# A change to a kernel

A Trainium2 kernel in Tile. Each change is traced through the code before it is run; then its result is given, and at the end why.

## The inputs

From the reference program:

~~~python
D_MODEL = 1024
BATCH = 1
SEQ = 1024
DEPTH = 1
ATT_GROUPS = ((128, 1), (512, 4), (2048, 16))
ATT_HEADS_PER_GROUP = 8
ATT_HEAD_DIM = 64
N_ATT_HEADS = len(ATT_GROUPS) * ATT_HEADS_PER_GROUP
ATT_QKV = N_ATT_HEADS * ATT_HEAD_DIM
ATT_WIDTH = ATT_HEADS_PER_GROUP * ATT_HEAD_DIM
ALIBI_MAX_EXP = 8.0
NEG_INF = -1e30
HGRN_EXPAND = 128
HGRN_HEADS = D_MODEL // HGRN_EXPAND
HGRN_KEY = HGRN_EXPAND
HGRN_VAL = D_MODEL // HGRN_HEADS
HGRN_FDIM = HGRN_HEADS * HGRN_KEY
HGRN_WIDTH = HGRN_HEADS * HGRN_VAL
HGRN_CHUNK = 64
D_FF = ((8 * D_MODEL + 3 * 256 - 1) // (3 * 256)) * 256
DEEPNORM_ALPHA = (2.0 * DEPTH) ** 0.25
DEEPNORM_BETA = (8.0 * DEPTH) ** -0.25
LN_EPS = 1e-5
RMS_EPS = 1e-6
IN_SPLITS = (ATT_QKV, ATT_QKV, ATT_QKV,
             HGRN_FDIM, HGRN_FDIM, HGRN_FDIM,
             HGRN_WIDTH, HGRN_WIDTH,
             D_MODEL, D_MODEL)
IN_COL_SCALE = (1.0, 1.0, DEEPNORM_BETA, 1.0, 1.0, 1.0, DEEPNORM_BETA, 1.0, 1.0, 1.0)
def setup_inputs(seed: int = 0) -> dict:
    key = jax.random.key(seed)
    ks = jax.random.split(key, 20)
    f32 = jnp.float32
    def nrm(k, shape, scale):
        return jax.random.normal(k, shape, f32) * scale
    x = nrm(ks[0], (BATCH, SEQ, D_MODEL), 1.0)
    ln_in_g = 1.0 + nrm(ks[1], (D_MODEL,), 0.02)
    ln_in_b = nrm(ks[2], (D_MODEL,), 0.02)
    piece_keys = jax.random.split(ks[3], len(IN_SPLITS))
    w_in = jnp.concatenate(
        [nrm(pk, (DEPTH, D_MODEL, c), (D_MODEL ** -0.5) * sc)
         for pk, c, sc in zip(piece_keys, IN_SPLITS, IN_COL_SCALE)], axis=-1)
    hgrn_lb = nrm(ks[4], (2, DEPTH + 1, HGRN_FDIM), 0.1)
    hgrn_norm_g = 1.0 + nrm(ks[5], (DEPTH, HGRN_VAL), 0.02)
    w_att_up = nrm(ks[6], (DEPTH, ATT_WIDTH, D_MODEL), ATT_WIDTH ** -0.5)
    w_hgrn_up = nrm(ks[7], (DEPTH, HGRN_WIDTH, D_MODEL), HGRN_WIDTH ** -0.5)
    w_o = nrm(ks[8], (DEPTH, D_MODEL, D_MODEL), (D_MODEL ** -0.5) * DEEPNORM_BETA)
    ln1_g = 1.0 + nrm(ks[9], (DEPTH, D_MODEL), 0.02)
    ln1_b = nrm(ks[10], (DEPTH, D_MODEL), 0.02)
    w_ffn_in = nrm(ks[11], (DEPTH, D_MODEL, 2 * D_FF), (D_MODEL ** -0.5) * DEEPNORM_BETA)
    w_ffn_out = nrm(ks[12], (DEPTH, D_FF, D_MODEL), (D_FF ** -0.5) * DEEPNORM_BETA)
    ln2_g = 1.0 + nrm(ks[13], (DEPTH, D_MODEL), 0.02)
    ln2_b = nrm(ks[14], (DEPTH, D_MODEL), 0.02)
    return {"x": x, "ln_in_g": ln_in_g, "ln_in_b": ln_in_b, "w_in": w_in,
            "hgrn_lb": hgrn_lb, "hgrn_norm_g": hgrn_norm_g,
            "w_att_up": w_att_up, "w_hgrn_up": w_hgrn_up, "w_o": w_o,
            "ln1_g": ln1_g, "ln1_b": ln1_b, "w_ffn_in": w_ffn_in, "w_ffn_out": w_ffn_out,
            "ln2_g": ln2_g, "ln2_b": ln2_b}
def setup_inputs(seed=0):
    import zlib
    import numpy as np
    out = dict(_drawn_inputs(seed))
    spreads = {}
    factors = {'hgrn_lb': 8.0,
     'hgrn_norm_g': 23.431,
     'ln1_g': 7.75,
     'ln1_b': 7.914,
     'ln2_g': 20.715,
     'ln2_b': 21.707,
     'w_att_up': 4.952}
    for name, (base, spread) in spreads.items():
        noise = np.random.default_rng([zlib.crc32(name.encode()), seed]).standard_normal(out[name].shape)
        drawn = base * np.exp(spread * noise) if base else spread * noise
        out[name] = __import__('jax').numpy.asarray(drawn.astype(out[name].dtype))
    for name, factor in factors.items():
        out[name] = (out[name] * factor).astype(out[name].dtype)
    return out
~~~

## The kernel

This version passes the check below. Parts that the changes do not touch are left out, as marked.

~~~python
import math
from contextlib import ExitStack
import numpy as np
import concourse.bass as bass
import concourse.tile as tile
from concourse import mybir
from concourse._compat import with_exitstack
F32 = mybir.dt.float32
F32R = mybir.dt.float32r
I32 = mybir.dt.int32
AF = mybir.ActivationFunctionType
OP = mybir.AluOpType
AX = mybir.AxisListType
PSUM = bass.MemoryType.PSUM
DRAM = bass.MemoryType.DRAM
D = 1024
T = 1024
KT = D // 128
HALF = 512
# ... lines 20 to 23 left out
LN_EPS = 1e-5
# ... lines 25 to 32 left out
def make_tables():
    p = np.arange(128)
    ident = np.eye(128, dtype=np.float32)
    parts = [ident]
    for tau in range(4):
        t = np.zeros((128, 128), np.float32)
        src = 32 * ((p // 4) % 4) + (8 * tau - 4 + p // 16) % 32
        t[src, p] = 1.0
        parts.append(t)
    i, u = p // 32, p % 32
    m = np.zeros((128, 8, 4, 2), np.float32)
    for tt in range(8):
        tok = (128 * tt - 64 + p) % T
        m[p, tt, tok % 4, tok // 512] = 1.0
    parts.append(m.reshape(128, 64))
    c = np.arange(256)
    rel = 64 + p[:, None] - c[None]
    parts.append(np.where(np.abs(rel) <= 64, -np.abs(rel), NEG).astype(np.float32))
    c = np.arange(192)
    for h in range(2):
        s = 128 * h + 4 * u + i
        rel = s[:, None] - (c[None] + 64 * h)
        parts.append(np.where(np.abs(rel) <= 64, -4 * np.abs(rel), NEG).astype(np.float32))
    c = np.arange(128)
    for h in range(2):
        e, il = i // 2, i % 2
        rel = 32 * h + u[:, None] - (c % 64)[None]
        same = il[:, None] == (c // 64)[None]
        parts.append(np.where(same, -16 * np.abs(rel), NEG).astype(np.float32))
    half = p // 64
# ... lines 63 to 69 stand in the diff
    evac_ahead = 1000
    def __init__(self, ctx, tc, x, ln_in_g, ln_in_b, w_in, hgrn_lb, hgrn_norm_g, w_att_up, w_hgrn_up,
                 w_o, ln1_g, ln1_b, w_ffn_in, w_ffn_out, ln2_g, ln2_b, tabs, out, dbg=None):
        self.tc, self.nc, self.ctx = tc, tc.nc, ctx
        self.x = x[0]
        self.ln = {"in": (ln_in_g, ln_in_b), "1": (ln1_g[0], ln1_b[0]), "2": (ln2_g[0], ln2_b[0])}
        self.w_in, self.lbw, self.ng = w_in[0], hgrn_lb, hgrn_norm_g[0]
        self.wa, self.wr, self.wo = w_att_up[0], w_hgrn_up[0], w_o[0]
        self.wfi, self.wfo, self.tabs, self.out = w_ffn_in[0], w_ffn_out[0], tabs, out[0]
# ... lines 79 to 83 left out
        self.cst = ctx.enter_context(tc.tile_pool(name="cst", bufs=1))
        self.tiny = ctx.enter_context(tc.tile_pool(name="tiny", bufs=1))
        self.pad(self.cst, CST_PAD)
        self.wpool = self.pool("wp", "right")
        self.wp = self.wpool.__enter__()
        dram = ctx.enter_context(tc.tile_pool(name="dram", bufs=1, space=DRAM))
        def scratch(name, n):
            if name in self.dbg:
                return [self.dbg[name][i] for i in range(n)]
            return [dram.tile([128, 1024], F32, name=f"{name}{i}") for i in range(n)]
# ... lines 94 to 100 stand in the diff
                     for h in range(8)]
        self.at_d = [{(k, g): dram.tile([128, T], F32, name=f"at{j}{k}{g}") for k in "qkv" for g in range(3)}
                     for j in range(4)]
        self.td = [dram.tile([128, 4, HALF], F32, name=f"td{i}") for i in range(3)]
        self.gd = {p: dram.tile([128, NF // 2, HALF], F32, name=f"gd{p}") for p in range(1, 8)}
        self.consts()
    def pad(self, pool, n):
        if n:
            self.nc.gpsimd.memset(pool.tile([128, n // 4], F32, name=f"pad{n}"), 0.0)
    def ps_pj(self, i=None):
        if i is None:
            self.npj += 1
            i = self.npj
        return self.psum.tile([128, HALF], F32, tag=f"pj{i % 4}", name="pj", bufs=1)
    def ps_sd(self):
        return self.psum.tile([128, HALF], F32, tag="sd", name="sd", bufs=4)
    def consts(self):
        nc, cst = self.nc, self.cst
        tb = cst.tile([128, 384], F32, name="tabs_sb")
        nc.scalar.dma_start(tb[:, 0:128], self.tabs[:, 0:128])
        def rest():
            nc.scalar.dma_start(tb[:, 128:192], self.tabs[:, 640:704])
            nc.scalar.dma_start(tb[:, 192:384], self.tabs[:, 1600:TABW])
        self.rest = rest
        o = 0
        def take(n):
            nonlocal o
            v = tb[:, o:o + n]
            o += n
            return v
        self.ident = take(128)
# ... lines 132 to 155 stand in the diff
        return t
    def stats(self, pool, y, tag):
        nc = self.nc
        st = self.tiny.tile([128, 2, 6], F32, name=f"bn{tag}", tag="bnst", bufs=3)
        for j in range(2):
            nc.vector.bn_stats(st[:, j, :], y[:, HALF * j:HALF * (j + 1)])
        mv = self.tiny.tile([128, 4], F32, name=f"mv{tag}", tag="bnmv", bufs=3)
        self.rstd(mv, st)
        return mv
    def rstd(self, mv, st):
        nc = self.nc
        nc.vector.bn_aggr(mv[:, 0:2], st)
        nc.vector.tensor_scalar(mv[:, 2:3], mv[:, 1:2], LN_EPS, None, op0=OP.add)
        nc.gpsimd.tensor_tensor(mv[:, 2:3], mv[:, 2:3], self.mhalf[:, 0:1], OP.pow)
    def split(self, hi, lo, src, eng_hi="act", eng_lo="pool", key=None):
        nc = self.nc
        if eng_hi == "act":
            nc.scalar.copy(hi, src)
        else:
            nc.vector.tensor_copy(hi, src)
        e = nc.gpsimd if eng_lo == "pool" else nc.vector
        ins = e.tensor_sub(lo, src, hi.bitcast(F32))
        if key:
            self.ordered(key, ins)
    def ordered(self, key, ins):
        last = self.issued.get(key)
        if last is not None:
            self.tc.add_manual_dep(ins.ins, last, mybir.DependencyInfo(
                mybir.DependencyClass.NoSync, mybir.DependencyReason.DATA), reason=f"order of {key}")
        self.issued[key] = ins.ins.name
        return ins
    def queued(self, dst, src):
        self.ordered("loads", self.nc.sync.dma_start(dst, src))
# ... lines 189 to 191 left out
    def weights(self, w, r0, nk, c0, pool=None, bufs=2):
# ... lines 193 to 196 left out
        for k0 in range(0, nk, 4):
            hi, lo = self.granules(pool)
            self.split(hi, lo, raw[:, k0:k0 + 4, :])
            out += [(hi[:, k, :], lo[:, k, :]) for k in range(4)]
        return out
    def mm3(self, ps, whi, wlo, xhi, xlo, first, last, **kw):
        nc = self.nc
        nc.tensor.matmul(ps, whi, xhi, start=first, stop=False, **kw)
        nc.tensor.matmul(ps, whi, xlo, start=False, stop=False, **kw)
        nc.tensor.matmul(ps, wlo, xhi, start=False, stop=last, **kw)
    def project(self, w, nk, c0, xhi, xlo, evac):
        self.project_many([(w, nk, c0, evac, self.weights(w, 0, nk, c0))], xhi, xlo)
    def project_many(self, jobs, xhi, xlo):
        for h in range(2):
            s = slice(HALF * h, HALF * (h + 1))
            for _, nk, _, evac, ws in jobs:
                ps = self.ps_pj()
                for k, (hi, lo) in enumerate(ws):
                    self.mm3(ps, hi, lo, xhi[:, k, s], xlo[:, k, s], k == 0, k == nk - 1)
                with self.tc.high_priority(offset=self.evac_ahead):
                    evac(h, ps)
    def normalise(self, pool, y, x, mv):
        nc = self.nc
        nc.vector.scalar_tensor_tensor(mv[:, 3:4], mv[:, 0:1], -1.0, mv[:, 2:3], op0=OP.mult, op1=OP.mult)
        nc.scalar.activation(y, x, AF.Identity, bias=mv[:, 3:4], scale=mv[:, 2:3])
    def transposed(self, pool, n, q, g, b, v=None, bufs=2, on_act=(1, 3, 6)):
        nc = self.nc
        ps = self.ps_sd()
        for k in range(4):
            nc.tensor.transpose(ps[:, 128 * k:128 * (k + 1)], n[:, 128 * (4 * q + k):128 * (4 * q + k + 1)],
                                self.ident)
        if v is None:
            v = pool.tile([128, 4, 128], F32, name="tsv", tag="tsv", bufs=bufs)
        for k in range(4):
            kk = 4 * q + k
            p = ps[:, 128 * k:128 * (k + 1)]
            if kk in on_act:
                nc.scalar.activation(v[:, k, :], p, AF.Identity, bias=b[:, kk:kk + 1], scale=g[:, kk:kk + 1])
# ... lines 235 to 303 stand in the diff
            yield
    @staticmethod
    def order_src(ps, g, kind):
        if g == 0:
            return ps
        if g == 1 and kind != "q":
            return ps.rearrange("p (s r) -> p r s", r=4)
        return ps.rearrange("p (u i r) -> p r i u", i=4, r=4)
    @staticmethod
# ... lines 313 to 318 left out
    def plain(self, dst, g=0, kind="v"):
        nc = self.nc
        def evac(l, ps, add):
            t = self.evh()
            o, s = self.order_dst(t, g, kind), self.order_src(ps, g, kind)
            if add is None:
                nc.scalar.copy(o, s)
            else:
                nc.vector.tensor_tensor(o, self.order_src(add, g, kind), s, OP.add)
            nc.sync.dma_start(dst[:, HALF * l:HALF * (l + 1)], t)
        return evac
    def tanhs(self, dst):
        nc = self.nc
        def evac(l, ps, add):
            t = self.evh()
            if add is not None:
                nc.vector.tensor_add(t, add, ps)
            nc.scalar.activation(t, ps if add is None else t, AF.Tanh, scale=0.5)
            nc.sync.dma_start(dst[:, HALF * l:HALF * (l + 1)], t)
        return evac
    def silu2(self, dst):
        nc = self.nc
        def evac(l, ps, add):
            t, x = self.evh(), ps
            if add is not None:
                x = add
                nc.vector.tensor_add(x, add, ps)
            nc.scalar.activation(t, x, AF.Tanh, scale=0.5)
            nc.vector.scalar_tensor_tensor(t, t, 1.0, x, op0=OP.add, op1=OP.mult)
            nc.sync.dma_start(dst[:, HALF * l:HALF * (l + 1)], t)
        return evac
    def tiles(self):
        out, units = [], []
        for i in range(4):
            for h in (2 * i, 2 * i + 1):
                d = self.hg_d[h]
                for n, col, f in (("t0", HF, self.tanhs), ("t1", HB, self.tanhs), ("q", HQ, self.silu2),
                                  ("v", HI, self.plain), ("g", HG, self.silu2)):
                    out.append((col + 128 * h, f(d[n])))
                units.append((len(out), h, self.hgrn_pre, self.hgrn_side))
            for g in (1, 2, 0):
                for kind, off in (("q", AQ), ("k", AK), ("v", AV)):
                    out.append((off + 512 * g + 128 * i, self.plain(self.at_d[i][kind, g], g, kind)))
                if g == 2:
                    units.append((len(out), i, self.att_pre, self.att_far))
            units.append((len(out), i, self.near_pre, self.att_near))
        for i in range(16):
# ... lines 366 to 386 stand in the diff
            n, g, p = seq[i]
            a = A[g]
            with early(n):
                if p == 6:
                    a["s1"] = self.blk.tile([128, 4, 128], F32, name="ws1", tag=f"s1{g}", bufs=1)
                    nc.vector.tensor_add(a["s1"], a["a21"], a["a22"])
                    nc.gpsimd.tensor_sub(a["a21"], a["a11"], a["a21"])
                    nc.vector.tensor_sub(a["a11"], a["s1"], a["a11"])
                    a["s3"], a["s2"] = a["a21"], a["a11"]
                elif p == 3:
                    nc.vector.tensor_sub(a["a12"], a["a12"], a["s2"])
                    a["s4"] = a["a12"]
        def prep(i):
# ... lines 400 to 412 stand in the diff
            return t
# ... lines 414 to 430 stand in the diff
            for k in range(4):
                self.mm3(ps, hi[:, k, :], lo[:, k, :], xhi[:, k, :], xlo[:, k, :], p in (1, 2, 5) and k == 0, k == 3,
                         skip_group_check=True)
            pair = [f for _, f in tiles[4 * n + 2 * g:4 * n + 2 * g + 2]]
            with tc.high_priority(offset=self.evac_ahead):
                if p in (1, 6):
                    s["u"] = keep(ps, f"k1{g}")
                elif p == 5:
                    s["m5"] = keep(ps, f"k5{g}")
# ... lines 440 to 447 left out
            yield 4 * n + 2 * g + 2 if p == 4 else 0
# ... lines 449 to 459 left out
    def half3(self, name):
        return self.half(name).rearrange("p (k c) -> p k c", k=4)
    def fetch(self, n, name, src, halves=False):
        t = self.slot(n, name)
        if halves:
            for h in range(2):
                self.nc.sync.dma_start(t.rearrange("p (r h x) -> p h r x", r=4, h=2)[:, h],
                                       src[:, HALF * h:HALF * (h + 1)].rearrange("p (r x) -> p r x", r=4))
        else:
            self.nc.sync.dma_start(t, src)
        return t
    def turned(self, dst, cols):
        nc = self.nc
        for b in range(2):
            ps = self.ps_sd()
            for k in range(4):
                nc.tensor.transpose(ps[:, 128 * k:128 * (k + 1)], cols(4 * b + k), self.ident)
            nc.scalar.copy(dst[:, 4 * b:4 * b + 4, :], ps.rearrange("p (k d) -> p k d", k=4))
        return dst
    def att_small(self, n, w=8):
        return self.smt.tile([128, 2, w], F32, name=n, tag=n, bufs=1)
    def ttr(self, o, ps, bi, m):
        self.nc.vector.tensor_tensor_reduce(o, ps, bi, 1.0, -3e38, OP.add, OP.max, m)
    def att_bias(self, j, g):
        c0, c1 = ((0, 256), (256, 640), (640, 896))[g]
        n, two = c1 - c0, [self.half("bias") for _ in range(2 if g == 1 else 1)]
        out = [two[hd][:, 0:n] if g == 1 else two[0][:, n * hd:n * hd + n] for hd in range(2)]
        for hd, t in enumerate(out):
            self.nc.sync.dma_start(t, self.tabs[:, 704 + c0:704 + c1])
            self.nc.gpsimd.tensor_scalar(t, t, 8.0 * SLOPES[8 * g + 2 * j + hd], None, op0=OP.mult)
# ... lines 490 to 495 left out
    HD = (slice(0, 64), slice(64, 128))
    FAR = [(s, 128, s, 0) for s in (2, 3, 4, 5, 8)] + [(2, 640, 5, 640), (3, 640, 8, 640), (4, 640, 9, 0)]
# ... lines 498 to 500 left out
    def att_far(self, j, qk):
        nc, ident, HD, d = self.nc, self.ident, self.HD, self.at_d[j]
# ... lines 503 to 507 left out
        bias, bias2 = self.att_bias(j, 1), self.att_bias(j, 2)
        tiles = {n: self.slot(n, "pf") for n in (2, 3, 4, 5, 8)}
        tiles[9] = self.smt.tile([128, 256], F32, name="pf", tag="pf", bufs=1)
        nc.gpsimd.memset(LB, 0.0)
        def P1(r, hd):
            s, o = self.FAR[2 * r + hd][:2]
            return tiles[s][:, o:o + 384]
        def P2(r, hd):
            s1, _, s, o = self.FAR[2 * r + hd]
            if s1 != s:
                return tiles[s][:, o:o + 256].rearrange("p (e c) -> p e c", e=2)
            return tiles[s][:, 0:1024].rearrange("p (e c) -> p e c", e=2)[:, :, 0:128]
        yield 2
        for r in range(4):
            pss = [self.ps_sd() for _ in range(2)]
            for h in range(2):
                for hd, ps in enumerate(pss):
# ... lines 525 to 550 left out
        for r in range(4):
            for hd in range(2):
                s1, _, s2, _ = self.FAR[2 * r + hd]
# ... lines 554 to 597 left out
        O = [self.ps_sd(), self.ps_sd()]
# ... lines 599 to 615 left out
        OL = self.slot(7, "ol")
        for h in range(2):
            dst = OL[:, HALF * h:HALF * (h + 1)].rearrange("p (u i r) -> p r i u", i=4, r=4)
# ... lines 619 to 623 left out
        ps = self.ps_sd()
# ... lines 625 to 640 left out
    def att_near(self, j, pre):
        nc, ident, HD, d = self.nc, self.ident, self.HD, self.at_d[j]
        OL, N12, L12 = self.far
        q, k, bias = pre
# ... lines 645 to 648 left out
        def rows(tt, hd):
# ... lines 650 to 699 left out
        for tt in range(8):
# ... lines 701 to 705 left out
        def tile(tt, hd):
            return P[tt // 2][:, hd, tt % 2, :]
# ... lines 708 to 718 left out
        for tt in range(8):
            c = 128 * (tt % 4)
            nc.tensor.transpose(RL[tt // 4][:, c:c + 128], RB[:, tt].rearrange("p a d -> p (a d)"), ident)
        O = [self.ps_sd(), self.ps_sd()]
# ... lines 723 to 729 left out
        for n, (kt, o, c0, c1, t, p0) in enumerate(todo):
            for hd in range(2):
                first, last = id(o) not in begun, all(id(z[1]) != id(o) for z in todo[n + 1:])
# ... lines 733 to 735 left out
        cols = ((0, slice(64, 512), slice(0, 448)), (1, slice(0, 512), slice(448, 960)), (0, slice(0, 64), slice(960, 1024)))
        for b, src, dst in cols:
            nc.vector.tensor_mul(OL[:, dst], OL[:, dst], RL[b][:, src])
        for b, src, dst in cols:
# ... lines 740 to 742 left out
    def hgrn_setup(self):
        nc, cst = self.nc, self.cst1
# ... lines 745 to 773 left out
    def hgrn_dir(self, h, d, st):
        nc = self.nc
        ga, gb, gna = (z[:, d, h:h + 1] for z in (self.ga, self.gb, self.gna))
        t3 = st[f"t{d}"].rearrange("p (c i) -> p c i", i=128)
        q3 = st["q"].rearrange("p (c i) -> p c i", i=128)
        A = st["fa"][:, HALF * d:HALF * d + HALF].rearrange("p (c i) -> p c i", i=64)
# ... lines 780 to 790 left out
        nc.gpsimd.tensor_scalar(t3, t3, gna, ga, op0=OP.mult, op1=OP.add)
# ... lines 792 to 823 left out
    def hgrn_states(self, st, d, kT, vT):
# ... lines 825 to 827 left out
        E = None
        for b in range(2):
            ps = self.ps_sd().rearrange("p (k c) -> p k c", k=4)
            part = cs[4 * b:4 * b + 4]
# ... lines 832 to 834 left out
            for jj, c in enumerate(part):
                if E is not None:
                    nc.scalar.activation(S[:, c, :], E, AF.Copy, scale=dec[:, 1, c:c + 1])
                if c == cs[-1]:
                    continue
                En = self.sm.tile([128, 128], F32, name="hR", tag="hR", bufs=3)
                if E is None:
                    nc.vector.tensor_scalar(En, ps[:, jj, :], dec[:, 0, c:c + 1], None, op0=OP.mult)
                else:
                    nc.vector.scalar_tensor_tensor(En, E, dec[:, 1, c:c + 1], ps[:, jj, :], op0=OP.mult, op1=OP.add)
                    nc.vector.tensor_scalar(En, En, dec[:, 0, c:c + 1], None, op0=OP.mult)
                E = En
        return S
    def hgrn_scores(self, st, b):
        nc = self.nc
        px = self.ps_sd().rearrange("p (k c) -> p k c", k=4)
        py = self.ps_sd()[:, :256].rearrange("p (k c) -> p k c", k=4)
        N_, F_ = slice(0, 64), slice(64, 128)
        for jj in range(4):
            c = 4 * b + jj
            kf, qf, kb, qb = (st[n, d][:, c, :] for d in range(2) for n in ("ki", "qd"))
# ... lines 856 to 862 left out
        am = self.half3("ham")
# ... lines 864 to 868 left out
    def hgrn_out(self, st, b, am, vT, S):
        nc = self.nc
        po = self.ps_sd().rearrange("p (k c) -> p k c", k=4)
        for jj in range(4):
            c = 4 * b + jj
            terms = [(am[:, jj, :], vT[:, c, :])]
            if c > 0:
                terms.append((st["qd", 0][:, c, :], S[0][:, c, :]))
            if c < 7:
                terms.append((st["qd", 1][:, c, :], S[1][:, c, :]))
            for n, (l, r) in enumerate(terms):
                nc.tensor.matmul(po[:, jj, :], l, r, start=(n == 0), stop=(n == len(terms) - 1))
        ss = self.smt.tile([128, 4], F32, name="hss", tag="hss", bufs=2)
        sq, on = self.half3("hsq"), self.half3("hon")
        nc.scalar.activation(sq, po, AF.Square)
        nc.vector.tensor_reduce(ss, sq, AX.X, OP.add)
        nc.gpsimd.tensor_scalar(ss, ss, 1.0 / 128, RMS_EPS, op0=OP.mult, op1=OP.add)
        nc.gpsimd.tensor_tensor(ss, ss, self.mhalf[:, 0:4], OP.pow)
        nc.vector.tensor_mul(on, po, ss[:, :, None].to_broadcast([128, 4, 128]))
        return on
    def hgrn_side(self, h, st):
        nc = self.nc
        v = self.fetch(5, "hv", self.hg_d[h]["v"])
        st["fa"] = self.slot(6, "fa")
        for d in range(2):
            for _ in self.hgrn_dir(h, d, st):
                yield 1
            if d == 0:
                yield 1
        sg = self.fetch(8, "hg", self.hg_d[h]["g"])
        yield 1
        vT = self.turned(v.rearrange("p (k d) -> p k d", k=8), lambda c: v[:, 128 * c:128 * c + 128])
        k0 = self.hgrn_keys(st, 0)
        yield 3
        S = {0: self.hgrn_states(st, 0, k0, vT)}
        k1 = self.hgrn_keys(st, 1)
        yield 3
        S[1] = self.hgrn_states(st, 1, k1, vT)
        yield 3
        am = [self.hgrn_scores(st, b) for b in range(2)]
        yield -2
        on = [self.hgrn_out(st, b, am[b], vT, S) for b in range(2)]
        yield 2
        for b in range(2):
            pt = self.ps_sd()
            for jj in range(4):
                nc.tensor.transpose(pt[:, 128 * jj:128 * jj + 128], on[b][:, jj, :], self.ident)
            s = slice(HALF * b, HALF * (b + 1))
            nc.vector.scalar_tensor_tensor(sg[:, s], pt, self.ngc, sg[:, s], op0=OP.mult, op1=OP.mult)
        nc.scalar.dma_start(self.rec_d[h], sg)
    def pool(self, name, side="left"):
        return self.tc.tile_pool(name=name, bufs=1, side=side, reuse_waits="tile")
    def load_split(self, pool, src, hi, lo):
        raw = pool.tile([128, T], F32, name="st_raw", tag="st", bufs=4)
        self.nc.sync.dma_start(raw, src)
        self.split(hi, lo, raw)
    def phase1(self):
        tiles, units = self.tiles()
        blkpool, wspool, xpool = (self.pool(n, "right") for n in ("blk", "ws1", "xT"))
        self.blk, self.ws, xp = (z.__enter__() for z in (blkpool, wspool, xpool))
        self.xb = {n: [xp.tile([128, 4, HALF], F32R, name=f"x{n}{z}") for z in ("hi", "lo")]
                   for n in ("t4", "t3", "b22", "t1", "t2", "b21", "b11")}
        side = ExitStack()
        self.sm = self.evp = side.enter_context(self.pool("sm"))
# ... lines 933 to 947 stand in the diff
        for k in work:
            there = k or there
            if now:
                wait -= 1
                if wait <= 0:
                    w = next(now, None)
                    if w is None:
                        now = None
                    free = free or w is None or w < 0
                    wait = abs(w or 0)
            if units and there >= units[0][0]:
                n, i, fetch, rest = units[0]
                if free and pre is None:
                    pre = fetch(i)
                if now is None:
                    now, wait, free = rest(i, pre), 1, False
                    pre, units = None, units[1:]
            elif not units and not now:
                if late < 0:
                    pass
                elif late == 0:
# ... lines 969 to 971 left out
                    self.ah, self.al = (ap.tile([128, 4, T], F32R, name=z) for z in ("att_hi", "att_lo"))
                    rs = self.residual(self.sp, self.evp)
                elif late % 3 == 2:
                    next(rs, None)
                elif late % 6 == 4 and late <= 22:
                    i = late // 6
                    self.load_split(self.sp, self.att_d[i], self.ah[:, i, :], self.al[:, i, :])
                late += 1
        assert late > 23, late
        for z in (resp, xpool, wspool, blkpool):
            z.__exit__(None, None, None)
    def wo_chunk(self, hl, c):
        nc, wp = self.nc, self.wp
        hi, lo = hl
# ... lines 986 to 988 left out
        self.split(hi[:, :, s], lo[:, :, s], raw)
    def phase2(self):
        nc = self.nc
        gc, bc = self.col["g1"], self.col["b1"]
        with ExitStack() as es:
# ... lines 994 to 1008 left out
            def tgate(i):
                t = sp.tile([128, T], F32, name="tg", tag="st", bufs=4)
                nc.sync.dma_start(t, self.tg_d[i])
                return t
            for d in range(8):
                t = tgate(d)
                def evac(h, ps, d=d, t=t):
                    s = slice(HALF * h, HALF * (h + 1))
                    nc.vector.scalar_tensor_tensor(mrow(d, h), t[:, s], 1.0, ps, op0=OP.add, op1=OP.mult)
                self.load_split(sp, self.rec_d[d], self.rh[:, d, :], self.rl[:, d, :])
                self.project(self.wa, 4, 128 * d, self.ah, self.al, evac)
            wo = [[mp.tile([128, KT, HALF], F32R, name=f"wo0{n}") for n in ("hi", "lo")]]
            for d in range(8):
                t = tgate(8 + d)
                def evac(h, ps, d=d, t=t):
                    s = slice(HALF * h, HALF * (h + 1))
                    nc.vector.scalar_tensor_tensor(t[:, s], t[:, s], 1.0, ps, op0=OP.add, op1=OP.mult)
# ... lines 1026 to 1033 left out
            self.xb = {n: [hp.tile([128, 4, HALF], F32R, name=f"x{n}{z}") for z in ("hi", "lo")]
                       for n in ("t1", "b11", "b21", "t2")}
            wop = es.enter_context(self.pool("wop"))
            wo.append([wop.tile([128, KT, HALF], F32R, name=f"wo1{n}") for n in ("hi", "lo")])
# ... lines 1038 to 1041 left out
            def rest(t, y):
                with self.tc.high_priority(offset=2 * self.evac_ahead if t == 7 else 0):
                    mv = self.stats(yp, y, "1")
                    if t == 7:
                        nc.vector.tensor_scalar(y, y, mv[:, 0:1], mv[:, 2:3], op0=OP.subtract, op1=OP.mult)
                    else:
                        self.normalise(yp, y, y, mv)
                    on = (0, 1, 3, 4, 6, 7) if 4 <= t < 7 else (1, 3, 4, 6)
                    self.h1_blocks(yp, t, lambda q, v=None: self.transposed(yp, y, q, gc, bc, v, on_act=on),
                                   last=t >= 3)
                nc.scalar.dma_start(self.n1_d[t], y)
            for t in range(8):
                ms = []
                for k0 in (0, 4):
                    mh, ml = self.granules()
                    tk = slice(128 * (t % 4), 128 * (t % 4) + 128)
                    if t < 4:
                        for k in (0, 2):
                            self.split(mh[:, k:k + 2, :], ml[:, k:k + 2, :], m0[(k0 + k) // 2][:, :, tk],
                                       eng_lo="dve" if t == 0 and k0 else "pool")
# ... lines 1062 to 1092 left out
    PRODUCTS = {5: ("s1", "t1"), 1: ("a11", "b11"), 2: ("a12", "b21"), 6: ("s2", "t2"), 3: ("s4", "b22"),
                7: ("s3", "t3"), 4: ("a22", "t4")}
    def h1_blocks(self, pool, t, v, last=False):
        nc = self.nc
        c = slice(128 * (t % 4), 128 * (t % 4) + 128)
        def put(name, v):
            hi, lo = self.xb[name]
            self.split(hi[:, :, c], lo[:, :, c], v,
                       eng_lo="dve" if last else "pool")
# ... lines 1102 to 1109 left out
        def less(o, a, i, name):
            hi, lo = (z[:, :, c].bitcast(F32) for z in self.xb[name])
            nc.vector.tensor_sub(o, a, hi)
            nc.vector.tensor_sub(o, o, lo)
        t1, t2 = tmp(), tmp()
        b12 = v(0)
        less(t1, b12, 0, "b11")
        b22 = v(1)
# ... lines 1118 to 1120 left out
        t3 = tmp()
# ... lines 1122 to 1124 left out
        t4 = tmp()
        hi, lo = (z[:, :, c].bitcast(F32) for z in self.xb["b21"])
# ... lines 1127 to 1138 left out
    def wino_project(self, raws, evac, ahead=0):
        nc = self.nc
        A = {"sum": lambda: self.ws.tile([128, 4, 128], F32, name="wsum", tag="wsum", bufs=3)}
# ... lines 1142 to 1145 left out
        def product(n, bank, first):
            a, b = self.PRODUCTS[n]
            hi, lo = self.granules()
# ... lines 1149 to 1157 left out
        def keep(ps, pool=None, tag="wkeep", bufs=3):
# ... lines 1159 to 1190 left out
    def ffn_in(self):
        nc = self.nc
        with ExitStack() as es:
            hb = es.enter_context(self.pool("h1b"))
            for n in ("b22", "t3", "t4"):
                self.xb[n] = [hb.tile([128, 4, HALF], F32R, name=f"x{n}{z}") for z in ("hi", "lo")]
# ... lines 1197 to 1218 left out
            def sums(f):
                a11, a21, a12, a22 = (acts[f - 1 + i][:, HALF * l:HALF * (l + 1)] for i in range(2) for l in range(2))
                t = fp.tile([128, T], F32, name="fs", tag="fgl", bufs=2)
                s4 = fp.tile([128, T], F32, name="fs4", tag="fgh", bufs=2)[:, 0:HALF]
                s1, s2 = (t[:, HALF * i:HALF * (i + 1)] for i in range(2))
                nc.vector.tensor_add(s1, a21, a22)
                nc.vector.tensor_sub(a21, a11, a21)
                nc.vector.tensor_sub(s2, s1, a11)
                nc.vector.tensor_sub(s4, a12, s2)
                for p, z in ((5, s1), (6, s2), (7, a21), (3, s4)):
                    nc.sync.dma_start(self.gd[p][:, f // 2], z)
# ... lines 1230 to 1234 left out
            for i, n in enumerate(("b22", "t3", "t4")):
                for k in (0, 2):
# ... lines 1237 to 1239 left out
                    hi, lo = self.xb[n]
# ... lines 1241 to 1276 left out
    def ffn_out(self):
        nc, NP = self.nc, NF // 2
        with ExitStack() as es:
# ... lines 1280 to 1282 left out
            EARLY = len(self.first_rows)
            W = {(z, f): place(z, f) for z in ("11", "21", "12", "22") for f in range(NP) if z[0] == "2" or f >= EARLY}
# ... lines 1285 to 1289 left out
            def load(z, f):
                i, k = int(z[0]) - 1, int(z[1]) - 1
                r = 128 * (2 * f + i)
                self.queued(W[z, f], self.wfo[r:r + 128, HALF * k:HALF * (k + 1)])
            seq = [(p, f) for p in (1, 2, 6, 5, 3, 7) for f in range(NP)]
# ... lines 1295 to 1299 left out
            loaded, raws, ready, last, t2s = 0, {}, {}, {}, {}
            order = [("t1", f) for f in range(EARLY)] + [("t2", f) for f in range(EARLY)]
# ... lines 1302 to 1317 left out
            def pair(src):
                n = src.shape[1]
                hi, lo = (self.ws.tile([128, HALF], F32R, name=f"g{tag}", tag=tag, bufs=3)[:, :n]
# ... lines 1321 to 1323 left out
            def weights(src):
                hi, lo = (z.rearrange("p k c -> p (k c)") for z in self.granules())
# ... lines 1326 to 1334 left out
                    t2s[f] = fob.tile([128, HALF], F32, name="t2", tag="t2", bufs=NP)
                out, x, y = {"t1": (b["11"], b["12"], b["11"]), "t2": (t2s.get(f), b["22"], b["11"]),
                             "t4": (b["21"], b["21"], t2s.get(f)), "t3": (b["12"], b["22"], b["12"])}[z]
                self.ordered("sums", nc.vector.tensor_sub(out, x, y))
            def prep(i):
                nonlocal loaded
                if i >= len(seq):
                    return
                p, f = seq[i]
                a = acts(p, f)
                while loaded < min(len(loads), 4 + 3 * i // 2):
                    load(*loads[loaded])
                    loaded += 1
                src = t2s[f] if p == 6 else W[{1: "11", 2: "21", 5: "11", 7: "12", 3: "22"}[p], f]
                ready[i] = a, weights(src)
                for z in todo.get(i, ()):
                    extra(*z)
# ... lines 1352 to 1360 left out
            def finish(t):
                y, halves = Y[t], t > 5
                mv = self.tiny.tile([128, 4], F32, name="mv2", tag="bnmv", bufs=3)
# ... lines 1364 to 1456 left out
def kernel(**inputs):
# ... lines 1458 to 1461 left out
    for name in _INS + ["tabs"]:
        a = make_tables() if name == "tabs" else np.ascontiguousarray(inputs[name])
        arrays[f"in_{name}_dram"] = a
        args.append(nc.dram_tensor(f"in_{name}_dram", a.shape, mybir.dt.from_np(a.dtype), kind="ExternalInput").ap())
    args.append(nc.dram_tensor("out_0_dram", (1, T, D), F32, kind="ExternalOutput").ap())
# ... lines 1467 to 1470 left out
~~~

## The check

Each version is built for the chip and then run in the instruction-level simulator with its race detector on. The run must end, and the outputs must be finite and agree with the reference within bounds. A version can fail by a data race, a semaphore race, a deadlock, NaN or inf, wrong values, a read of memory that it has not written, or a refusal by the build. The simulator fills memory that was never written with NaN and refuses most reads of bytes that still belong to an earlier tile. Tile gives a tile its slot at its first write; tiles of one tag take their slots in the order in which the code first writes them, while other ready work may be reordered; a deadlock over slots is found when the kernel is built.

## Change 1, to the kernel above

~~~diff
--- before.py
+++ after.py
@@ -63,7 +63,7 @@
     parts.append(((p[:, None] <= p[None]) | (half[:, None] > half[None])).astype(np.float32))
     parts.append(((p % 64)[:, None] >= np.arange(64)[None]).astype(np.float32))
     return np.ascontiguousarray(np.concatenate(parts, axis=1), dtype=np.float32)
-CST_PAD = 160
+CST_PAD = 32
 SMT_PAD = 832
 TABW = 128 * 5 + 64 + 256 + 384 + 256 + 192
 class Block:
@@ -94,7 +94,6 @@
         self.att_d = scratch("att", 4)
         self.rec_d = scratch("rec", 8)
         self.tg_d = scratch("tg", 16)
-        self.ah_d = scratch("ah", 8)
         self.n1_d = scratch("n1", 8)
         self.ahs_d = scratch("ahs", 8)
         self.hg_d = [{n: dram.tile([128, T], F32, name=f"hg{h}{n}") for n in ("t0", "t1", "q", "v", "g")}
@@ -132,24 +131,32 @@
         self.selA = take(64)
         self.mx = take(128).bitcast(I32)
         self.my = take(64).bitcast(I32)
+        self.mv0 = cst.tile([128, 8, 4], F32, name="mv0")
         self.mhalf = cst.tile([128, 8], F32, name="mhalf")
         nc.vector.memset(self.mhalf, -0.5)
     def columns(self, pool):
-        nc = self.nc
-        rows = pool.tile([128, 128], F32, name="vrows")
-        at, r = {}, 0
-        for name, src, n in (("gin", self.ln["in"][0], 8), ("bin", self.ln["in"][1], 8), ("g1", self.ln["1"][0], 8),
-                             ("b1", self.ln["1"][1], 8), ("lb", self.lbw, 32), ("ng", self.ng, 1)):
-            nc.scalar.dma_start(rows[r:r + n, :], bass.AP(tensor=src.tensor, offset=src.offset, ap=[[128, n], [1, 128]]))
-            at[name] = r
-            r += n
-        ps = self.ps_sd()
-        nc.tensor.transpose(ps[:, :r], rows[:r, :], self.ident[:r, :r])
+        nc, parts = self.nc, []
         a, b = self.cst.tile([128, 32], F32, name="vc"), self.cst1.tile([128, 33], F32, name="vc1")
-        nc.vector.tensor_copy(a, ps[:, 0:32])
-        nc.vector.tensor_copy(b, ps[:, 32:65])
-        self.col = {n: a[:, at[n]:at[n] + 8] for n in ("gin", "bin", "g1", "b1")}
+        self.col = {n: a[:, 8 * i:8 * i + 8] for i, n in enumerate(("gin", "bin", "g1", "b1"))}
         self.lbraw, self.ngraw = b[:, 0:32], b[:, 32:33]
+        for k, names in enumerate(((("in", 0), ("in", 1)), (("1", 0), ("1", 1), self.lbw, self.ng))):
+            rows, r = pool.tile([64, 128], F32, name=f"vrows{k}"), 0
+            for z in names:
+                src, n = (self.ln[z[0]][z[1]], 8) if isinstance(z, tuple) else (z, 32 if z is self.lbw else 1)
+                nc.scalar.dma_start(rows[r:r + n, :], bass.AP(tensor=src.tensor, offset=src.offset,
+                                                              ap=[[128, n], [1, 128]]))
+                r += n
+            parts.append((rows, r))
+            yield
+        for k, (rows, r) in enumerate(parts):
+            ps = self.ps_sd()
+            nc.tensor.transpose(ps[:, :r], rows[:r, :], self.ident[:r, :r])
+            if k == 0:
+                nc.vector.tensor_copy(a[:, 0:16], ps[:, 0:16])
+            else:
+                nc.vector.tensor_copy(a[:, 16:32], ps[:, 0:16])
+                nc.vector.tensor_copy(b, ps[:, 16:49])
+            yield
     def vec_bcast(self, pool, src, name):
         t = pool.tile([128, D], F32, name=name)
         self.nc.scalar.dma_start(t, bass.AP(tensor=src.tensor, offset=src.offset, ap=[[0, 128], [1, D]]))
@@ -235,69 +242,119 @@
             else:
                 nc.vector.tensor_scalar(v[:, k, :], p, g[:, kk:kk + 1], b[:, kk:kk + 1], op0=OP.mult, op1=OP.add)
         return v
-    def phase0(self, pool):
-        nc, kept, rest = self.nc, [], []
+    def phase0(self, pool, work):
+        nc = self.nc
+        E = mybir.EngineType
+        xs, v = [], {}
         def hold(n):
-            t = pool.tile([128, D], F32, name=n, tag="xt", bufs=7)
+            t = pool.tile([128, D], F32, name=n, tag="xt", bufs=6)
             return t, [t[:, HALF * i:HALF * (i + 1)].rearrange("p (k c) -> p k c", k=4) for i in range(2)]
-        xs = []
-        def load():
-            tt = len(xs)
-            if tt < 8:
+        def load(n):
+            for _ in range(n):
+                tt = len(xs)
                 xs.append(hold("xt"))
                 for h in range(2 if tt == 0 else 1):
                     s = slice(HALF * h, HALF * (h + 1)) if tt == 0 else slice(0, D)
-                    nc.sync.dma_start(xs[tt][0][:, s], self.x[128 * tt:128 * (tt + 1), s])
-        for tt in range(8):
-            for _ in range(4 if tt == 0 else 1):
-                load()
-            xt, (t1, t2) = xs[tt]
-            if tt == 0:
-                self.columns(pool)
-                gc, bc = self.col["gin"], self.col["bin"]
-            if tt == 1:
-                self.rest()
-            mv = self.stats(pool, xt, "0")
-            self.normalise(pool, xt, xt, mv)
-            nc.scalar.dma_start(self.ah_d[tt], xt)
+                    self.queued(xs[tt][0][:, s], self.x[128 * tt:128 * (tt + 1), s])
+        def stats(tt):
+            st = self.tiny.tile([128, 2, 6], F32, name="bn0", tag="bnst", bufs=3)
+            for j in range(2):
+                nc.vector.bn_stats(st[:, j, :], xs[tt][0][:, HALF * j:HALF * (j + 1)])
+            mv = self.mv0[:, tt, :]
+            nc.vector.bn_aggr(mv[:, 0:2], st)
+            nc.gpsimd.tensor_scalar(mv[:, 2:3], mv[:, 1:2], LN_EPS, None, op0=OP.add)
+            nc.gpsimd.tensor_tensor(mv[:, 2:3], mv[:, 2:3], self.mhalf[:, 0:1], OP.pow)
+            nc.gpsimd.tensor_scalar(mv[:, 3:4], mv[:, 0:1], mv[:, 2:3], -1.0, op0=OP.mult, op1=OP.mult)
+        def norm(tt, q):
+            x, mv = xs[tt][0][:, HALF * q:HALF * (q + 1)], self.mv0[:, tt, :]
+            nc.scalar.activation(x, x, AF.Identity, bias=mv[:, 3:4], scale=mv[:, 2:3])
+        def put(tt, name, src, lo="dve"):
             c = slice(128 * (tt % 4), 128 * (tt % 4) + 128)
-            def put(name, v, c=c):
-                hi, lo = self.xb[name]
-                self.split(hi[:, :, c], lo[:, :, c], v, eng_lo="dve")
-            if tt < 4:
-                v = [self.half3("v11"), self.half3("v21") if tt == 0 else
-                     pool.tile([128, 4, 128], F32, name=f"v21{tt}")]
-                kept.append(v)
-                for q, n in enumerate(("b11", "b21")):
-                    self.transposed(pool, xt, q, gc, bc, v[q], on_act=(1, 3, 4, 6))
-                    put(n, v[q])
-                yield
-                continue
-            b11, b21 = kept[tt - 4]
+            hi, low = self.xb[name]
+            self.split(hi[:, :, c], low[:, :, c], src, eng_lo=lo)
+        def turn(tt, q, dst, act):
+            gc, bc = self.col["gin"], self.col["bin"]
+            return self.transposed(pool, xs[tt][0], q, gc, bc, dst, on_act=[4 * q + k for k in act])
+        cols = self.columns(pool)
+        with self.tc.manual_schedule(engines={E.PE, E.DVE, E.Activation, E.Pool}):
+            load(4)
+            next(cols)
+            next(work)
+            load(2)
+            next(work)
+            for tt in range(4):
+                v[tt] = self.half3("v11"), self.half3("v21") if tt == 0 else \
+                    pool.tile([128, 4, 128], F32, name=f"v21{tt}")
+            stats(0)
+            next(cols)
+            next(cols)
+            norm(0, 0)
+            norm(0, 1)
+            turn(0, 0, v[0][0], (1, 3))
+            stats(1)
+            put(0, "b11", v[0][0], "pool")
+            norm(1, 0)
+            stats(2)
+            turn(1, 0, v[1][0], (1, 3))
+            norm(2, 0)
+            put(1, "b11", v[1][0], "pool")
+            stats(3)
+            turn(2, 0, v[2][0], (1, 3))
+            put(2, "b11", v[2][0])
+            norm(3, 0)
+            next(work)
+            turn(3, 0, v[3][0], (0, 1, 3))
+            put(3, "b11", v[3][0])
+            next(work)
+            norm(1, 1)
+            turn(0, 1, v[0][1], (1, 3))
+            put(0, "b21", v[0][1])
+            norm(2, 1)
+            turn(1, 1, v[1][1], (1, 3))
+            put(1, "b21", v[1][1])
+            norm(3, 1)
+            turn(2, 1, v[2][1], (1, 3))
+            put(2, "b21", v[2][1])
+            turn(3, 1, v[3][1], (1, 3))
+            put(3, "b21", v[3][1])
+        self.rest()
+        next(cols)
+        load(2)
+        for tt in range(4, 8):
+            b11, b21 = v[tt - 4]
+            stats(tt)
+            for q in range(2):
+                norm(tt, q)
+            t1, t2 = xs[tt][1]
             _, (b12, b22) = hold("vt")
-            self.transposed(pool, xt, 0, gc, bc, b12, on_act=(0, 1, 3))
+            turn(tt, 0, b12, (0, 1, 3))
             nc.vector.tensor_sub(t1, b12, b11)
-            put("t1", t1)
-            self.transposed(pool, xt, 1, gc, bc, b22, on_act=(4, 5, 7))
+            turn(tt, 1, b22, (0, 1, 3))
             nc.vector.tensor_sub(t2, b22, t1)
-            put("t2", t2)
-            rest.append((put, b12, b22, b21, b11))
-        for put, b12, b22, b21, b11 in rest:
-            nc.vector.tensor_sub(b12, b22, b12)
-            put("t3", b12)
-        for put, b12, b22, b21, b11 in rest:
-            put("b22", b22)
-        for put, t3, b22, b21, b11 in rest:
-            nc.vector.tensor_sub(b21, b21, b11)
-            nc.vector.tensor_sub(b21, b21, t3)
-            put("t4", b21)
+            put(tt, "t2", t2)
+            put(tt, "t1", t1, "pool")
+            nc.gpsimd.tensor_sub(b12, b22, b12)
+            nc.vector.tensor_sub(b21, b21, t2)
+            v[tt] = b12, b22, b21
+            for _ in range(2):
+                next(work)
+        for i, name in enumerate(("t3", "b22", "t4")):
+            for tt in range(4, 8):
+                put(tt, name, v[tt][i])
+            if i < 2:
+                next(work)
+                next(work)
+        for _ in cols:
+            pass
     def residual(self, pool, vecs):
         nc = self.nc
         g, b = self.ln["in"]
         gb, bb = self.vec_bcast(vecs, g, "ginb"), self.vec_bcast(vecs, b, "binb")
         for tt in range(8):
             a = pool.tile([128, D], F32, name="a0", tag="st", bufs=4)
-            nc.sync.dma_start(a, self.ah_d[tt])
+            nc.sync.dma_start(a, self.x[128 * tt:128 * (tt + 1), :])
+            mv = self.mv0[:, tt, :]
+            nc.scalar.activation(a, a, AF.Identity, bias=mv[:, 3:4], scale=mv[:, 2:3])
             nc.vector.scalar_tensor_tensor(a, a, ALPHA, gb, op0=OP.mult, op1=OP.mult)
             nc.vector.scalar_tensor_tensor(a, bb, ALPHA, a, op0=OP.mult, op1=OP.add)
             nc.scalar.dma_start(self.ahs_d[tt], a)
@@ -366,21 +423,37 @@
             out.append((GA + 128 * i, self.tanhs(self.tg_d[i])))
         return out, units
     ORDER = (1, 2, 6, 5, 7, 3, 4)
-    def block(self, n, g, name):
-        t = self.blk.tile([128, 4, 128], F32, name=f"w{name}", tag=f"{name}{g}", bufs=1)
+    def block(self, n, g, name, pool=None):
+        if pool is None:
+            t = self.blk.tile([128, 4, 128], F32, name=f"w{name}", tag=f"{name}{g}", bufs=1)
+        else:
+            t = pool.tile([128, 4, 128], F32, name="wfirst", tag="wfirst", bufs=3)
         c, r = self.cols[4 * n + 2 * g + int(name[1]) - 1], HALF * (int(name[2]) - 1)
-        self.nc.sync.dma_start(t, self.w_in[r:r + HALF, c:c + 128].rearrange("(k p) c -> p k c", p=128))
+        self.queued(t, self.w_in[r:r + HALF, c:c + 128].rearrange("(k p) c -> p k c", p=128))
         return t
-    def stream(self, tiles):
+    def stream(self, tiles, pool):
         nc, tc = self.nc, self.tc
         self.cols = [c for c, _ in tiles]
-        seq = [(n, g, p) for n in range(len(tiles) // 4) for p in self.ORDER for g in range(2)]
+        O = self.ORDER
+        order = [(n, O[:2]) for n in (0, 1)] + [(n, O[2:]) for n in (0, 1)] + [(n, O) for n in range(2, len(tiles) // 4)]
+        seq = [(n, g, p) for n, part in order for p in part for g in range(2)]
         after = {6: "a11", 7: "a21", 3: "a12", 4: "a22"}
-        A = [{b: self.block(0, g, b) for b in ("a11", "a12", "a21", "a22")} for g in range(2)]
-        state = [{}, {}]
+        A, first = [{}, {}], {}
+        for b in ("a11", "a12"):
+            for g in range(2):
+                A[g][b] = self.block(0, g, b)
+        yield
+        for n, b in ((1, "a11"), (0, "a21"), (0, "a22")):
+            for g in range(2):
+                if n:
+                    first[g, 1] = self.block(n, g, b, pool)
+                else:
+                    A[g][b] = self.block(n, g, b)
+        yield
+        state = [[{}, {}], [{}, {}]]
         ready = {}
         def early(n):
-            return tc.high_priority(offset=self.evac_ahead if n else 0)
+            return tc.high_priority(offset=self.evac_ahead if n > 1 else 0)
         def sums(i):
             if i >= len(seq):
                 return
@@ -400,13 +473,17 @@
             if i >= len(seq):
                 return
             n, g, p = seq[i]
+            if n == 1 and p == 2:
+                first[g, 2] = self.block(1, g, "a12", pool)
             with early(n):
                 ready[i] = self.granules()
-                self.split(*ready[i], A[g][self.PRODUCTS[p][0]])
+                self.split(*ready[i], first[g, p] if n == 1 and p < 3 else A[g][self.PRODUCTS[p][0]])
             if p in after and 4 * n + 4 < len(tiles):
                 A[g][after[p]] = self.block(n + 1, g, after[p])
-        def bank(n, g, b):
-            return self.ps_pj(2 * g + (n + b) % 2)
+        def bank(n, g, p):
+            if (n, p) in ((0, 5), (1, 2)):
+                return self.ps_sd()
+            return self.ps_pj(2 * g + (n + (p == 1)) % 2)
         def keep(ps, tag):
             t = self.ws.tile([128, HALF], F32, name="wkeep", tag=tag, bufs=1)
             nc.scalar.copy(t, ps)
@@ -414,17 +491,11 @@
         for i in range(3):
             prep(i)
         for i, (n, g, p) in enumerate(seq):
-            if i == 2:
-                for j in range(4, 7):
-                    sums(j)
-                prep(4)
-            if i >= 2:
-                sums(i + 5)
-            if i != 1:
-                prep(i + 3)
-            s = state[g]
-            if p in (1, 2):
-                s[p] = bank(n, g, p)
+            sums(i + 5)
+            prep(i + 3)
+            s = state[n % 2][g]
+            if p in (1, 2) or p == 5 and n < 2:
+                s[min(p, 2)] = bank(n, g, p)
             ps = s[1 if p in (1, 6, 7, 4) else 2]
             hi, lo = ready.pop(i)
             xhi, xlo = self.xb[self.PRODUCTS[p][1]]
@@ -933,15 +1004,9 @@
         self.smt = side.enter_context(self.pool("smt"))
         self.pad(self.smt, SMT_PAD)
         self.cst1 = side.enter_context(self.pool("cst1"))
-        work = self.stream(tiles)
         with self.pool("p0") as p0:
-            norm = self.phase0(p0)
-            for _ in range(4):
-                next(norm)
-            for _ in range(2):
-                next(work)
-            for _ in norm:
-                pass
+            work = self.stream(tiles, p0)
+            self.phase0(p0, work)
         self.hgrn_setup()
         self.slp = side.enter_context(self.pool("slp"))
         there, wait, pre, now, late, free = 0, 0, None, None, -4, True
~~~

### Trace

1. Hunks in order.
 - `CST_PAD` goes from 160 to 32.
 - Scratch `ah_d` goes.
 - `mv0` [128, 8, 4] joins pool `cst`.
 - `columns` becomes a generator with two row tiles and two transposes in `sd` banks.
 - `phase0` takes `work`. Tag `xt` goes from 7 to 6 slots, four engines come under `manual_schedule`, and the calls to `work` move inside `phase0`.
 - `residual` reloads `x` and normalises it with `mv0`.
 - `block` may take a pool (tag `wfirst`, 3 slots), and its loads join the "loads" chain.
 - `stream` gains two bare yields, reorders `seq` for n = 0 and 1, and has `state` per parity of n.
 - `bank` sends (0, 5) and (1, 2) to `sd`.
 - The prologue of `stream` is simplified.
 - `phase1` builds `work` inside `p0`.

2. Space in `cst`. `mv0` takes 8 * 4 * 4 = 128 bytes per partition, and the pad shrinks by 160 - 32 = 128 bytes. The pad's memset covers 32 // 4 = 8 columns of a [128, 8] tile. The sum in this pool is unchanged.

3. `columns`. The first `next(cols)` loads 16 rows. The second loads 8 + 8 + 32 + 1 = 49 rows. The third transposes k = 0 and writes `a[:, 0:16]`, which holds gin and bin. All three are traced before `turn(0, 0, ...)` reads those columns. The fourth, after `self.rest()`, writes `a[:, 16:32]` and `b` (33 columns, from 16 to 49) before `hgrn_setup`. Row counts match the slices, so each new name has its writer.

4. `stats` and `norm`. `mv[:, 0:2]` comes from `bn_aggr`, column 2 from the pow on `mhalf`, column 3 from mean * rstd * -1. GpSimd touches only SBUF here. `norm` reads columns 2 and 3 after they are written, and `residual` reads the same eight rows later. Nothing writes `mv0` after that in the printed lines, so the removed `ah_d` store and its reload have a replacement.

5. Tag `xt`. First writes run xs0 to xs5, then xs6, xs7, then the four `vt` tiles. xs6 and xs7 need xs0 and xs1, whose last readers are the second-half `turn` calls at tt = 0 and 1, traced earlier. vt4 and vt5 take the slots of xs2 and xs3. vt6 needs xs4, whose `t1`, `t2` are last read at trip tt = 4; vt7 similarly needs xs5. No later tile is required to free an earlier one.

6. Tag `wfirst`. Four tiles share three slots: (g0, p1), (g1, p1), (g0, p2), (g1, p2). The fourth is created in `prep(7)`, run at i = 4. The first is last read by the split in `prep(4)`, run at i = 1. Of the loads that split needs only its own, earlier in the chain, so no cycle appears through the loads.

7. PSUM. (1, 2) takes two `sd` banks at i = 6, 7 and (0, 5) takes two at i = 10, 11. There are four `sd` banks and four `pj` banks, eight in all. At trip tt = 7 the `turn` calls can rotate through the remaining two. The evacuations of p = 2 are in left-out lines, so their release cannot be checked further.

8. The calls to `work` need counting, because each product reads a whole activation tile. How far does each `next(work)` run? The first stops at the `yield` after the a11 and a12 loads. The second stops at the `yield` after `for n, b in ((1, "a11"), (0, "a21"), (0, "a22"))`. The third enters `for i in range(3): prep(i)` and then the loop over `seq`. The hunk is contiguous from there to the printed `for k in range(4):`, with no yield between. So the third call runs `sums(5)`, `prep(3)` and the twelve matmuls of i = 0.

9. What does i = 0 read? `seq[0]` is (0, 0, 1), and `PRODUCTS[1]` is `("a11", "b11")`. The moving operands are `xhi[:, k, :]` and `xlo[:, k, :]`, all 512 columns of the `b11` pair, for k = 0 to 3.

10. Who writes those columns? `put` uses `c = slice(128 * (tt % 4), 128 * (tt % 4) + 128)`. Before the third call the code has `put(0, "b11", ...)`, `put(1, ...)` and `put(2, ...)`, covering columns 0 to 383. The order is then `norm(3, 0)`, `next(work)`, `turn(3, 0, v[3][0], (0, 1, 3))`, `put(3, "b11", v[3][0])`. Columns 384 to 511 are written only after the matmuls are traced.

11. Can the scheduler repair this? Tile derives dependencies from traced order, so the later `put` against the earlier matmul is a write after a read: the split must wait for the matmul. In addition PE, DVE, Activation and Pool are all named in `manual_schedule`, and nothing printed moves a later write in front of the read. The earlier code ran `for _ in range(4): next(norm)` before its first `next(work)`, so all four column blocks existed. That protection is removed.

12. Are the bytes perhaps written by something else? `self.xb` tiles are created in `phase1` from the fresh pool `xT`, and the printed lines fill them only by `put`. On this first pass 128 columns of each of four k rows, hi and lo, are untouched. The simulator holds NaN there.

13. The other calls, briefly. The fourth call is i = 1, also `b11`, after `put(3, "b11")`: complete. Trip tt = 4 runs i = 2, 3 on `b21`, all four blocks written. Trips 5 and 6 run n = 1 on `b11` and `b21`. Trip 7 runs i = 8, 9 on `t2` after the put for tt = 7. Then i = 10, 11 read `t1` and i = 12, 13 read `t3`, both complete. Only i = 0 is early.

14. Weighing. Slots, banks and the new statistics show no fault in the printed lines. The early product is met on every schedule, in the first matmuls of the kernel: it would read `b11` columns 384 to 511 before anything has written them. NaN in the outputs is the nearest alternative label. The forecast is a failure through a read of memory that was never written.

Verdict before the run: it reads memory that it has not written, or goes out of bounds (chance of passing: 4 in 100).

### Result

The version read memory that it had not written, or went out of bounds.

~~~text
RuntimeError: Attempt to read data for sbuf tensor xb11hi_227 (id: 22) accessed memory that's partially uninitialized
~~~

## Trying a fix

Steps 9 to 12 found this: `xb11hi_227` is the hi half of `self.xb["b11"]`, partially uninitialized in columns 384 to 511 when i = 0 reads it. The repair must trace `put(3, "b11", ...)` before product 0, so here the third `next(work)` moves down.

~~~diff
--- before.py
+++ after.py
@@ -303,7 +303,7 @@
             put(2, "b11", v[2][0])
             norm(3, 0)
-            next(work)
             turn(3, 0, v[3][0], (0, 1, 3))
             put(3, "b11", v[3][0])
+            next(work)
             next(work)
             norm(1, 1)
~~~

Both b11 products, i = 0 and i = 1, now follow all four column blocks, and Tile makes them wait for the last split. No tile, bank or load is added, and the number of `next(work)` calls stays the same. The moved `sums(5)` does nothing, and `prep(3)` needs only a block already queued. The remaining risk is a second fault in the reordered banks or left-out evacuations that the early stop hid. Chance of passing: 90 in 100.

The patched version gave wrong values.

~~~text
output 0 (1, 1024, 1024): relative error 5.207e-02 (under 2e-2 is asked for); farthest at (0, 673, 249): 22.454442977905273 for 4.193282604217529
~~~

### A second try, on top of the first

The run shows the first fault gone; another that it hid now shows: relative error 5.207e-02 where under 2e-2 is asked for. Change 1 runs p = 1 and 2 of n = 1 before the rest of n = 0. So (0, g, 4) stands at 16 and 17 in `seq`, and (1, g, 6) at 18 and 19, two places later instead of six. At i = 13, `sums(18)` adds `a["a21"]` and `a["a22"]`, but only the following `prep(16)` replaces `a22` by the block of n = 1. Both `s1` and `s2` then hold a block of n = 0, as does `s4`; i = 14 repeats it for g = 1. The set-off is the new `order` with `sums(i + 5)` ahead of `prep(i + 3)`. A repair must renew `a22` first; swapping the calls suffices for both g.

~~~diff
--- before.py
+++ after.py
@@ -492,6 +492,6 @@
             prep(i)
         for i, (n, g, p) in enumerate(seq):
+            prep(i + 3)
             sums(i + 5)
-            prep(i + 3)
             s = state[n % 2][g]
             if p in (1, 2) or p == 5 and n < 2:
~~~

At i = 13 and 14 the new `a22` is now in place before the sums read it, and Tile makes them wait for its load. The other sums read blocks renewed earlier. At i = 9, `prep(12)` replaces only `a21`, while `sums(14)` reads `a12` and `s2`; later blocks behave alike. No tile or slot is added. The risks are a slot cycle through the queued loads, which recounting does not show, or one more fault in left-out lines. Chance of passing: 91 in 100.

The patched version passed the check.

The passing run confirms the two moves together. The second move was not tested alone, and the patched version was not run on a chip. They cure both faults: product 0 follows all four `b11` puts, and the n = 1 sums use the renewed `a22`. Given up is product 0's place ahead of `turn(3, 0, ...)`. The swap reverses the two calls at every i. `sums` emits work only for p = 6 and p = 3, so the traced order changes only at those steps, and only i = 13 and 14 need it.

## Why change 1 failed

Tile takes dependencies from traced order. A `put` traced after a matmul is a write after its read, so nothing moves it ahead. The refusal of partly unwritten SBUF is the check's rule. Before the change, the four `next(norm)` calls ahead of the first `next(work)` protected the full-width read. No chip run is shown; in the printed code nothing puts the right values into columns 384 to 511 before product 0 reads them.

The second fault falls under the same rule: a read binds to the block that the shared entry `A[g]` holds when the read is traced. A later `block` call cannot alter it. The stale block had been written in full, so no uninitialized read was there to refuse; only the comparison with the reference showed it. The kernel before the change finished each n before the next began, so `sums` at i + 5 came after the `prep` that renewed `a22`.

The trace in hindsight. The forecast before the first run was right, and by the real cause. Steps 8 to 10 decided it: no `yield` before product 0, the full-width read of `b11`, and the three puts traced by then. The message settles step 12's question about another writer of those bytes.

Step 13 asks only whether the activation operands are written and does not follow `sums(i + 5)` against `prep(i + 3)`, so the stale `a22` was missed until the values came out wrong. Step 7 left the release of the p = 2 banks open, as those lines are not printed; the patched version keeps the same `bank` lines and passes.

To carry over. When a generator's prologue is rewritten and its `next` calls are spread among producers, count what each call runs up to the next `yield` and compare every operand it reads with the writes traced before it. When `seq` is reordered, recount lookahead distances such as `i + 5` and `i + 3` against the step that replaces the shared block.
